# A change to a kernel

A Trainium2 kernel in raw Bass. Each change is traced through the code before it is run; then its result is given, and at the end why.

## The inputs

From the reference program:

~~~python
D_MODEL = 1024
BATCH = 1
SEQ = 128
DEPTH = 1
DEC_BATCH = 1
DEC_SEQ = 512
PAST_LEN = 128
GRID_W = 64
D_CONV = D_MODEL // 2
CONV_GROUPS = 8
CONV_WIDTH = 3
GLA_HEADS = 4
GLA_DV = (D_MODEL - D_CONV) // GLA_HEADS
GLA_DK = GLA_DV // 2
GLA_DK_TOT = GLA_HEADS * GLA_DK
GLA_DV_TOT = GLA_HEADS * GLA_DV
GLA_LOW_RANK = 16
GLA_TAU = 16.0
GLA_CHUNK = 64
N_EXPERTS = 16
EC_CAPACITY_FACTOR = 2
D_EXPERT = 1024
N_MOD = 6
EPS = 1e-6
SPLIT_SIZES = (D_CONV, D_CONV, D_CONV, GLA_DK_TOT, GLA_DK_TOT, GLA_DV_TOT, GLA_DV_TOT, 2 * GLA_LOW_RANK)
P_TOT = 3 * D_CONV + 2 * GLA_DK_TOT + 2 * GLA_DV_TOT + 2 * GLA_LOW_RANK
kernel_name = "hybrid_conv_gla_ec_moe_diffusion_step"
_drawn_inputs = setup_inputs
def setup_inputs(seed: int = 0) -> dict:
    key = jax.random.key(seed)
    ks = jax.random.split(key, 24)
    nrm = lambda k, shape, s: jax.random.normal(k, shape, jnp.float32) * s
    D = D_MODEL
    return {
        "x_prompt": nrm(ks[0], (BATCH, SEQ, D), 1.0),
        "x_sample": nrm(ks[1], (DEC_BATCH, DEC_SEQ, D), 1.0),
        "state_gla_fwd": nrm(ks[2], (DEC_BATCH, DEPTH, GLA_HEADS, GLA_DK, GLA_DV), 0.5),
        "state_gla_bwd": nrm(ks[3], (DEC_BATCH, DEPTH, GLA_HEADS, GLA_DK, GLA_DV), 0.5),
        "c": nrm(ks[4], (DEC_BATCH, D), 1.0),
        "c_ctx": nrm(ks[5], (D,), 1.0),
        "w_mod": nrm(ks[6], (DEPTH, D, N_MOD * D), 0.5 * D ** -0.5),
        "b_mod": nrm(ks[7], (DEPTH, N_MOD * D), 0.02),
        "g_norm1": 1.0 + nrm(ks[8], (DEPTH, D), 0.02),
        "g_norm2": 1.0 + nrm(ks[9], (DEPTH, D), 0.02),
        "w_in": nrm(ks[10], (DEPTH, D, P_TOT), D ** -0.5),
        "w_conv": nrm(ks[11], (DEPTH, CONV_WIDTH, D_CONV), CONV_WIDTH ** -0.5),
        "b_conv": nrm(ks[12], (DEPTH, D_CONV), 0.02),
        "w_a_up_f": nrm(ks[13], (DEPTH, GLA_LOW_RANK, GLA_DK_TOT), GLA_LOW_RANK ** -0.5),
        "b_a_f": 1.0 + nrm(ks[14], (DEPTH, GLA_DK_TOT), 0.5),
        "w_a_up_b": nrm(ks[15], (DEPTH, GLA_LOW_RANK, GLA_DK_TOT), GLA_LOW_RANK ** -0.5),
        "b_a_b": 1.0 + nrm(ks[16], (DEPTH, GLA_DK_TOT), 0.5),
        "g_gla_norm": 1.0 + nrm(ks[17], (DEPTH, GLA_HEADS, GLA_DV), 0.02),
        "w_out": nrm(ks[18], (DEPTH, D, D), D ** -0.5),
        "w_router": nrm(ks[19], (DEPTH, D, N_EXPERTS), D ** -0.5),
        "w_gate": nrm(ks[20], (DEPTH, N_EXPERTS, D, D_EXPERT), D ** -0.5),
        "w_up": nrm(ks[21], (DEPTH, N_EXPERTS, D, D_EXPERT), D ** -0.5),
        "w_down": nrm(ks[22], (DEPTH, N_EXPERTS, D_EXPERT, D), D_EXPERT ** -0.5),
        "g_final": 1.0 + nrm(ks[23], (D,), 0.02),
    }
def setup_inputs(seed=0):
    import zlib
    import numpy as np
    out = dict(_drawn_inputs(seed))
    spreads = {}
    factors = {'state_gla_fwd': 8.0,
     'state_gla_bwd': 8.0,
     'g_norm2': 7.779,
     'b_conv': 8.0,
     'g_gla_norm': 8.0,
     'g_final': 2.898}
    for name, (base, spread) in spreads.items():
        noise = np.random.default_rng([zlib.crc32(name.encode()), seed]).standard_normal(out[name].shape)
        drawn = base * np.exp(spread * noise) if base else spread * noise
        out[name] = __import__('jax').numpy.asarray(drawn.astype(out[name].dtype))
    for name, factor in factors.items():
        out[name] = (out[name] * factor).astype(out[name].dtype)
    return out
~~~

## The kernel

This version passes the check below. Parts that the changes do not touch are left out, as marked.

~~~python
from contextlib import ExitStack
import concourse.bass as bass
from concourse import mybir
F32 = mybir.dt.float32
F32R = mybir.dt.float32r
U32 = mybir.dt.uint32
I32 = mybir.dt.int32
ALU = mybir.AluOpType
ACT = mybir.ActivationFunctionType
AX = mybir.AxisListType
P = 128
D = 1024
KC = D // P
# ... lines 14 to 19 left out
H, DK, DV = 4, 64, 128
# ... lines 21 to 26 left out
SLOTS = CAP_L + CAP_C
# ... lines 28 to 31 left out
R_ALL = 104
# ... lines 33 to 36 left out
SLOT = 4 * D * 4
RING = 229368 // 32 * 32 - RING_SLOTS * SLOT
# ... lines 39 to 41 left out
A_GFIN = A_G2B + 8192
# ... lines 43 to 71 left out
B_ADD = B_GFC + 1024
assert B_ADD + 1024 <= RING and W_XR + 8192 <= RING
PAD = 32
# ... lines 75 to 81 stand in the diff
    jobs += ["xb0", "att0", "att1", "mod8", "xb1", "modT8", "rb", "o0", "att2", "rbT", "o1", "att3", "oT0", "xb2"]
    jobs += ["oT1", "o2", "att4", "xb3", "o3", "oT2", "g1_0", "o4", "oT3", "g1_1", "oT4"]
    jobs += ["wo0", "wo1", "x2T0", "x2T1", "lg0", "wo2", "lg1", "x2T2", "wo3", "lg2", "x2T3", "lg3", "pT", "wo4", "g2_0", "g2_1", "x2T4", "ixT", "lg4", "pTc", "ixTc", "pcT"]
    return jobs
KV_PAIRS = [(0, 7), (1, 6), (2, 5), (3, 4), (8, 9)]
JOBS = first_phase_jobs()
OPENED = ["q0", "q1", "k0"]
LATE = ["wo0", "oT4", "wo1", "x2T0", "wo2", "x2T1", "lg0", "lg1", "wo3", "x2T2", "lg2", "wo4", "x2T3", "lg3", "pT"]
HELD = {"q0": "modT3", "q1": "modT3", "k0": "modT3", "mod5": "la2", "wo4": "pT"}
FORCED = {"g2_0": 2, "g2_1": 1, "x2T4": 2, "ixT": 0, "lg4": 3, "pTc": 1, "ixTc": 3, "pcT": 1}
PAIR, BEFORE = {}, {}
def claims_in_order():
    names = JOBS[:JOBS.index("mod1")] + OPENED
    names += [n for n in JOBS[JOBS.index("mod1"):JOBS.index("wo0")] if n not in OPENED and n not in LATE]
    return names + LATE + JOBS[JOBS.index("wo4") + 1:]
CLAIMS = claims_in_order()
def place_jobs():
    last = [None] * 4
    at = CLAIMS.index
# ... lines 101 to 110 left out
assert sorted(CLAIMS) == sorted(JOBS)
MOD_ORDER = [0, 2, 1, 3, 4, 9, 5, 10, 6, 11, 7, 8]
UNITS = ["mod0", "mod2", "qk", "mod1", "mod3", "v", "mod4", "mod9", "mod5", "xc", "xv", "mod10", "mod6", "og", "mod11",
         "mod7", "xb", "mod8", "wo0", "wo1"]
# ... lines 115 to 126 stand in the diff
    return JOBS.index(name)
def build(nc, x_prompt, x_sample, s_fwd, s_bwd, c, c_ctx, w_mod, b_mod, g_norm1, g_norm2, w_in, w_conv, b_conv,
          w_a_up_f, b_a_f, w_a_up_b, b_a_b, g_gla_norm, w_out, w_router, w_gate, w_up, w_down, g_final,
          y_prompt, y_sample, new_f, new_b):
    ctx = ExitStack()
    with ctx:
        def at(name, offset, shape, dt=F32):
            return nc.alloc_sbuf_tensor_at(name, shape, dt, offset=offset)
        def sem(name):
            return ctx.enter_context(nc.semaphore(name))
# ... lines 137 to 146 left out
        ident = small("ident", [P, P])
        param = small("param", [P, R_ALL + 24])
# ... lines 149 to 185 left out
        p1w = [at(f"p1w{i}", RING + slot * SLOT, [P, KC, 512]) for i, slot in enumerate(P1_SLOTS)]
        p1w.append(at("p1w5", W_HI, [P, KC, 512]))
        p1w.append(at("p1w6", A_X, [P, KC, 512]))
        w_lo = [at(f"w_lo{i}", RING + P1_SLOTS[i] * SLOT, [P, KC, 512], F32R) for i in range(2)]
# ... lines 190 to 209 left out
        param_rows = at("param_rows", A_GFIN + 1024, [R_ALL, P])
        second_rows = at("second_rows", A_GFIN + 1536, [6, 512])
# ... lines 212 to 247 left out
        pairs = [ctx.enter_context(nc.psum_tensor(f"pair{i}", [P, 2 * 512], F32)) for i in range(4)]
        names = """job_done prm_in tail_in decay_in st_in const_ready mask_ready param_ready silu_ready o_root
            silu_zero decay_zero modrow_ready mod_sum mod_ready scale_ready ss_ready root_ready
            xr_ready hT_low hT_high raw_even raw_odd hT_hi_ready hT_ready whi_ready wlo_ready yThi_ready yTlo_ready alow_ready qk_first qk_second abs_ready min_ready softplus_ready cum_ready
# ... lines 252 to 254 left out
            smax_ready probs_ready probsT_ready selr_ready idx_ready wo4_read x2c_ready rootc_ready xrc_ready xs_ctx xTc_done xTp_first xT_first state_out fin_state dve_chain act_chain
# ... lines 256 to 259 left out
        (job_done, prm_in, tail_in, decay_in, st_in, const_ready, mask_ready, param_ready, silu_ready, o_root,
         silu_zero, decay_zero, modrow_ready, mod_sum, mod_ready, scale_ready, ss_ready, root_ready,
         xr_ready, hT_low, hT_high, raw_even, raw_odd, hT_hi_ready, hT_ready, whi_ready, wlo_ready, yThi_ready, yTlo_ready, alow_ready, qk_first, qk_second, abs_ready, min_ready, softplus_ready, cum_ready,
# ... lines 263 to 265 left out
         exp_ready, smax_ready, probs_ready, probsT_ready, selr_ready, idx_ready, wo4_read, x2c_ready, rootc_ready, xrc_ready, xs_ctx, xTc_done, xTp_first, xT_first, state_out, fin_state, dve_chain,
         act_chain, pool_chain, gu_used, dl_done, d_used, xTp_done, xT_lat, xT_ctx, xT_zero, gul_done, silu_lat, silu_ctx,
         act_l_ready, act_c_ready, aTp_l, aTp_c, aT_ready, aTc_ready, yl_ready, yc_ready, yl_added, yc_added, sums_in,
         left_in, last_added, last_ready, last_sq, last_sum, last_root, last_out, tables_ready, pad_ready,
         fss_ready, froot_ready, gfin_in, fin_ready, fin_out, fin_out_c, finv_ready, fin_scaled, fin_pool) = [sem(n) for n in names]
        x_in = [sem(f"x_in{t}") for t in range(NT)]
        sums_back = [sem(f"sums_back{t}") for t in range(NT)]
        p1_full = [sem(f"p1_full{i}") for i in range(7)]
# ... lines 274 to 280 stand in the diff
        for t in range(NT):
            read_by[f"xT{t}"] = [(hT_low, t + 1), (hT_high, t + 1)]
            read_by[f"v{t}"] = [(v_sb_ready, t + 1)]
            read_by[f"att{t}"] = [(att_ready, 2 * (t + 1))]
            read_by[f"o{t}"] = [(o_sq, t + 1), (o_norm, t + 1)]
            read_by[f"oT{t}"] = [(yb_ready, t + 1)]
            read_by[f"wo{t}"] = [(wo_read, 2 * t + 2)]
            read_by[f"x2T{t}"] = [(h2_low, t + 1), (h2_high, t + 1)]
            read_by[f"lg{t}"] = [(lg_ready, t + 1)]
        read_by["wo4"] = [(wo4_read, 2)]
        read_by["rb"] = [(rb_ready, 1)]
        read_by["rbT"] = [(rbT_ready, 1)]
        read_by["pTc"] = [(probsT_ready, 2)]
        read_by["ixT"] = [(idx_ready, 1)]
        read_by["ixTc"] = [(idx_ready, 2)]
        read_by["pcT"] = [(idx_ready, 3)]
        for i, n in enumerate(("q0", "q1", "k0", "k1")):
            read_by[n] = [(qk_first, i + 1), (qk_second, i + 1)]
        for h in range(H):
            read_by[f"la{h}"] = [(abs_ready, h + 1), (min_ready, h + 1)]
            read_by[f"ks{h}"] = [(ksT_ready, h + 1)]
# ... lines 302 to 313 left out
        def rounded(unit):
            return wo_hi[int(unit[2])] if unit[:2] == "wo" else w_hi
        def tile(t):
            return slice(t * P, (t + 1) * P)
        def tokens_raw(k):
            return raw[k // (KC // 2)][:, k % (KC // 2), :]
        def claim(pe, name):
            if BEFORE[name]:
                for signal, value in read_by[BEFORE[name]]:
                    pe.wait_ge(signal, value)
            return pairs[PAIR[name]]
# ... lines 325 to 327 left out
        def result(eng, name):
            eng.wait_ge(job_done, job(name) + 1)
            return pairs[PAIR[name]]
# ... lines 331 to 338 left out
        def in_fours(rows):
            return rows.rearrange("p (j q) -> p j q", j=4)
# ... lines 341 to 345 left out
        def _(sp):
            def load_unit(n):
                name = UNITS[n]
                place, turns = unit_place(name)
                if turns:
                    last = max(i for i in range(n) if PLACES[i] == place)
                    sp.wait_ge(job_done, job(last_job(UNITS[last])) + 1)
                if name.startswith("mod"):
                    src = w_mod[0, :, 512 * int(name[3:]):512 * (int(name[3:]) + 1)]
                elif name.startswith("wo"):
# ... lines 356 to 362 stand in the diff
            sp.dma_start(param_rows[R_BA:R_BA + H, 0:DK], b_a_f[0].rearrange("(h d) -> h d", d=DK)).then_inc(prm_in, 16)
            sp.dma_start(param_rows[R_BA:R_BA + H, DK:P], b_a_b[0].rearrange("(h d) -> h d", d=DK)).then_inc(prm_in, 16)
            for t in range(NT):
                src = x_sample[0, tile(t), :] if t < NT - 1 else x_prompt[0]
# ... lines 367 to 372 stand in the diff
            for r in range(0, P, 2 * LR):
                sp.dma_start(w_decay[r:r + LR, :, 0:DK], w_a_up_f[0].rearrange("r (h d) -> r h d", d=DK)
                             ).then_inc(decay_in, 16)
                sp.dma_start(w_decay[r + LR:r + 2 * LR, :, DK:P], w_a_up_b[0].rearrange("r (h d) -> r h d", d=DK)
# ... lines 377 to 382 stand in the diff
            for n in range(UNITS.index("mod4"), UNITS.index("xb")):
                load_unit(n)
# ... lines 385 to 387 left out
            for n in range(UNITS.index("xb"), UNITS.index("wo1")):
# ... lines 389 to 392 left out
            load_unit(UNITS.index("wo1"))
            sp.wait_ge(job_done, job("o4") + 1)
            for t in range(NT):
                src = x_sample[0, tile(t), :] if t < NT - 1 else x_prompt[0]
                sp.dma_start(x_sb[:, t, :], src).then_inc(x_in[t], 16)
            def load_rows(n):
# ... lines 399 to 401 left out
                src = w[0, e, half * 512:(half + 1) * 512, :]
                sp.dma_start(ring[n % TURNS].rearrange("p k n -> p (k n)"), src.rearrange("(p k) n -> p (k n)", p=P)
# ... lines 404 to 447 left out
        def _(pool):
# ... lines 449 to 557 left out
        def _(act):
# ... lines 559 to 564 left out
            for r0, src in (
                (R_BMOD, b_mod[0].rearrange("(r p) -> r p", p=P)),
                (R_G1, g_norm1[0].rearrange("(r p) -> r p", p=P)),
                (R_G2, g_norm2[0].rearrange("(r p) -> r p", p=P)),
                (R_CONV, w_conv[0].rearrange("w (r p) -> (w r) p", p=P)),
# ... lines 570 to 577 stand in the diff
                         param[:, R_C:R_C + 2 * KC].rearrange("p (v k) -> p v k", v=2), ACT.Silu
                         ).then_inc(silu_ready, 1)
            act.wait_ge(const_ready, 1)
            a.activation(smax[:, 0, 0:1], one_col[:, 0:1], ACT.Sqrt)
            def mod_row(u):
                pp = result(act, f"mod{u}")
                i = MOD_ORDER.index(u)
                if i >= 2:
                    act.wait_ge(job_done, job(f"modT{MOD_ORDER[i - 2]}") + 1)
                a.activation(mod_rows[:, i % 2, :], pp[:, 0:512], ACT.Copy).then_inc(modrow_ready, 1)
# ... lines 588 to 597 left out
            for t in range(NT):
                pp = result(act, f"xT{t}")
                a.activation(raw[0][:, :, tile(t)], pp[:, 0:512].rearrange("p (k n) -> p k n", n=P), ACT.Copy
                             ).then_inc(hT_low, 1)
# ... lines 602 to 616 stand in the diff
                                       scale=scale1[:, k, v:v + 1])
                ins.then_inc(raw_odd, 1)
            def tokens_hi(k):
                act.wait_ge(raw_odd if k % 2 else raw_even, k // 2 + 1)
# ... lines 621 to 644 stand in the diff
                    ins = a.activation(split(dst[d * DK:(d + 1) * DK, 2 * int(name[1]), :]), halves(pp[0:DK, :]), ACT.Copy)
                ins.then_inc(qk_first, 1)
            def decay(h):
                pp = result(act, f"la{h}")
                if h:
                    act.wait_ge(ks_ready, h)
                a.activation(split(work_b[:, :]), halves(pp), ACT.Abs, bias=param[:, R_BA + h:R_BA + h + 1]
# ... lines 652 to 662 left out
            def ks_turn(h):
                pp = result(act, f"ks{h}")
                a.activation(ksT[:, :, h, :], pp[:, 0:T].rearrange("p (t n) -> p t n", n=P), ACT.Copy
                             ).then_inc(ksT_ready, 1)
            def values(t):
                pp = result(act, f"v{t}")
                a.activation(v_sb[:, t, :], pp[:, 0:512], ACT.Copy).then_inc(v_sb_ready, 1)
            def conv_input(j):
                pp = result(act, f"xc{j}")
                a.activation(split(u_sb[:, j, :]), halves(pp), ACT.Copy).then_inc(xc_ready, 1)
# ... lines 673 to 702 left out
            def centre_tap(j):
                act.wait_ge(u_ready, j + 1)
                a.activation(yT[:, j, :], u_sb[:, j, :], ACT.Identity,
                             scale=param[:, R_CONV + CH + j:R_CONV + CH + j + 1],
                             bias=param[:, R_BCONV + j:R_BCONV + j + 1]).then_inc(conv_mid, 1)
# ... lines 708 to 723 left out
            def gate_row(name, v, dst, ready):
                pp = result(act, name)
                a.activation(dst[:, v, :], pp[:, :], ACT.Copy).then_inc(ready, 1)
            def key_values(i):
                pp = result(act, f"kv{i}")
                for half, n in enumerate(KV_PAIRS[i]):
                    f_dst = final_state[0:DK] if n == NCH - 1 else None if n == NCH_LAT - 1 else states[0:DK, n + 1]
                    b_dst = final_state[DK:P] if n == NCH_LAT else None if n == 0 else states[DK:P, n - 1]
                    src = pp[:, 512 * half:512 * half + 512].rearrange("p (h n) -> p h n", h=H)
# ... lines 733 to 762 left out
            def mixed_hi(t):
# ... lines 764 to 766 left out
                a.activation(yT_hi[:, t % 2, :, :], yT[:, :, tile(t)], ACT.Copy).then_inc(yThi_ready, 1)
# ... lines 768 to 791 left out
            def h2_turn(t, half=0):
# ... lines 793 to 795 left out
                rows = slice(KC // 2 * half, KC // 2 * half + KC // 2)
                a.activation(h2T[t % 2][:, rows, :], pp[:, 512 * half:512 * half + 512].rearrange("p (k n) -> p k n", n=P),
                             ACT.Copy).then_inc((h2_low, h2_high)[half], 1)
# ... lines 799 to 807 left out
            def ctx_half(half):
# ... lines 809 to 811 left out
                a.activation(xr[:, 0, cols], pp[:, cols], ACT.Copy).then_inc(wo4_read, 1)
# ... lines 813 to 851 left out
            def expert(e, k):
# ... lines 853 to 861 left out
                else:
# ... lines 863 to 867 left out
                    for t in (0, 1, 4):
                        act.wait_ge(*((fin_ready, t + 1) if t < 3 else (fin_pool, 2)))
                        a.activation(x_sb[:, t, :], x_sb[:, t, :], ACT.Copy, scale=rms[:, 5, t:t + 1]).then_inc(fin_scaled, 1)
# ... lines 871 to 875 left out
            for kind, (y, left) in enumerate(((y_l, left_l), (y_c, left_c))):
# ... lines 877 to 883 left out
        def _(dve):
            v = nc.vector
            steps = [0]
            def link(ins):
                steps[0] += 1
# ... lines 889 to 895 stand in the diff
                                            op0=ALU.mult, op1=ALU.mult))
                link(v.scalar_tensor_tensor(out=r[:, 4, cols], in0=mean, scalar=EPS, in1=r[:, 4, cols],
# ... lines 898 to 925 left out
            def modulation(u):
                pp = result(dve, f"modT{u}")
                src = pp[:, 0:512].rearrange("p (j g r) -> p j r g", j=4, g=4)[:, :, 0:2, :]
                cols = slice(4 * u, 4 * u + 4)
                v.tensor_reduce(mod[:, cols, :], src, AX.X, ALU.add).then_inc(mod_sum, 1)
                dve.wait_ge(mod_sum, MOD_ORDER.index(u) + 1)
                bias = second[:, u - 6, :] if 6 <= u < 10 else param[:, R_BMOD + 4 * u:R_BMOD + 4 * u + 4]
                v.tensor_tensor(mod[:, cols, :], mod[:, cols, :], bias.unsqueeze(2).to_broadcast([P, 4, 2]),
                                ALU.add).then_inc(mod_ready, 1)
            def scales(dst, chunk, g_row, u, lo, hi):
                dve.wait_ge(mod_ready, u)
                v.scalar_tensor_tensor(out=dst[:, lo:hi, :], in0=mod[:, chunk + lo:chunk + hi, :], scalar=1.0,
                                       in1=param[:, g_row + lo:g_row + hi].unsqueeze(2).to_broadcast([P, hi - lo, 2]),
                                       op0=ALU.add, op1=ALU.mult).then_inc(scale_ready, 1)
            dve.wait_ge(root_ready, 1)
            inverse_of(rms, slice(0, NT), EPS)
            for t in range(NT):
                v.tensor_scalar(xn[:, t, :], x_sb[:, t, :], rms[:, 5, t:t + 1], None, ALU.mult).then_inc(xr_ready, 1)
            for t in range(NT):
                pp = result(dve, f"xT{t}")
                v.tensor_copy(raw[1][:, :, tile(t)], pp[:, 512:1024].rearrange("p (k n) -> p k n", n=P)
                              ).then_inc(hT_high, 1)
            dve.wait_ge(param_ready, 1)
            modulation(0)
            modulation(2)
            splits = [0]
# ... lines 952 to 961 stand in the diff
            dve.wait_ge(hT_high, NT)
            def modulated(k):
                for i, cols in enumerate((slice(0, T_LAT), slice(T_LAT, T))):
# ... lines 965 to 967 left out
            def tokens_lo(k):
                dve.wait_ge(hT_hi_ready, k + 1)
# ... lines 970 to 992 stand in the diff
                    ins = v.tensor_copy(split(dst[d * DK:(d + 1) * DK, 2 * int(name[1]) + 1, :]), halves(pp[DK:P, :]))
                ins.then_inc(qk_second, 1)
            def decay(h):
                pp = result(dve, f"la{h}")
                dve.wait_ge(abs_ready, h + 1)
                v.tensor_scalar(split(work_a[:, :]), halves(pp), param[:, R_BA + h:R_BA + h + 1], 0.0,
# ... lines 999 to 1001 left out
                link(v.tensor_tensor(work_a[:, :], work_a[:, :], work_b[:, :], ALU.subtract))
# ... lines 1003 to 1015 left out
                v.tensor_tensor(chunks(work_a[DK:P, :]),
                                work_b[DK:P, 0:T:C].unsqueeze(2).to_broadcast([DK, NCH, C]),
                                chunks(work_b[DK:P, :]), ALU.subtract).then_inc(diff_ready, 1)
# ... lines 1019 to 1025 left out
            split_lo("v", 0)
            q_k("q1", qd)
            split_lo("v", 1)
            q_k("k0", kd)
            split_lo("v", 2)
            pp = result(dve, "alow")
            v.tensor_copy(split(a_lowT[:, :]), halves(pp)).then_inc(alow_ready, 1)
            q_k("k1", kd)
            split_lo("v", 3)
            dve.wait_ge(mask_ready, 4)
            decay(0)
# ... lines 1037 to 1042 stand in the diff
            split_lo("xc", 3)
            decay(2)
            split_lo("xv", 0)
            split_lo("xv", 1)
            modulation(5)
            split_lo("xv", 2)
            split_lo("xv", 3)
            modulation(10)
            def gated_input(j):
                pp = result(dve, f"xv{j}")
# ... lines 1053 to 1055 left out
            def side_taps(j):
                dve.wait_ge(conv_mid, j + 1)
                w0 = param[:, R_CONV + j:R_CONV + j + 1]
                w2 = param[:, R_CONV + 2 * CH + j:R_CONV + 2 * CH + j + 1]
# ... lines 1060 to 1093 left out
            def state(n, d):
                rows = slice(0, DK) if d == 0 else slice(DK, P)
# ... lines 1096 to 1160 left out
            def mixed_lo(t):
                dve.wait_ge(yThi_ready, t + 1)
                v.tensor_tensor(yT_lo[:, :, tile(t)], yT[:, :, tile(t)], yT_hi[:, t % 2, :, :].bitcast(F32),
                                ALU.subtract).then_inc(yTlo_ready, 1)
# ... lines 1165 to 1176 left out
            for half in range(2):
                rows = slice(4 * half, 4 * half + 4)
# ... lines 1179 to 1194 left out
            split_lo("wo0", 2)
# ... lines 1196 to 1198 left out
            split_lo("wo0", 3)
# ... lines 1200 to 1205 left out
            for j in range(4):
                split_lo("wo1", j)
            gated(4)
# ... lines 1209 to 1215 stand in the diff
            ins.then_inc(wscaled_ready, 1)
            def high_chunks(t):
                pp = result(dve, f"x2T{t}")
# ... lines 1219 to 1222 left out
            def router_row(t):
                pp = result(dve, f"lg{t}")
                v.scalar_tensor_tensor(out=logits[:, t, :], in0=pp[:, 0:E], scalar=rms[:, 5, t:t + 1],
                                       in1=shift_rows[:, vec(t), :], op0=ALU.mult, op1=ALU.add).then_inc(lg_ready, 1)
            for t in range(NT - 1):
# ... lines 1228 to 1231 left out
                for half in range(2):
                    cols = slice(512 * half, 512 * half + 512)
# ... lines 1234 to 1250 left out
            def softmax(lo, hi, turn):
# ... lines 1252 to 1257 left out
                dve.wait_ge(exp_ready, turn)
# ... lines 1259 to 1264 left out
                if turn == 1:
                    v.tensor_copy(probs_half[:, :], pp[0:48, 0:2 * P]).then_inc(probsT_ready, 1)
                else:
                    v.tensor_copy(probsT[:, lo * P:hi * P], pp[0:E, 0:P]).then_inc(probsT_ready, 1)
                dve.wait_ge(probsT_ready, turn)
# ... lines 1270 to 1324 left out
            def tokens(e, k):
# ... lines 1326 to 1328 left out
                src = pairs[2][:, :].rearrange("p (b n) -> p b n", b=2)[:, :, 0:4 * SLOTS].rearrange(
# ... lines 1330 to 1332 left out
                v.tensor_tensor(dst, src, by(scale2[:, :, 1:2]), ALU.mult).then_inc(xT_ctx, 1)
# ... lines 1334 to 1406 left out
            for b in range(2):
                v.tensor_copy(add_l[64 * b:64 * b + 64, :].rearrange("p (c n) -> p c n", c=2),
                              ident[64 * b:64 * b + 64, 64 * b:64 * b + 64].unsqueeze(1).to_broadcast([64, 2, 64]))
            for b in range(4):
                v.tensor_copy(add_c[32 * b:32 * b + 32, :].rearrange("p (c n) -> p c n", c=4),
                              ident[32 * b:32 * b + 32, 32 * b:32 * b + 32].unsqueeze(1).to_broadcast([32, 4, 32]))
# ... lines 1413 to 1421 left out
        @block.tensor
        def _(pe):
# ... lines 1424 to 1430 stand in the diff
                assert JOBS[done[0]] == name, (JOBS[done[0]], name)
# ... lines 1432 to 1444 stand in the diff
                pp = claim(pe, f"mod{u}")
                for k in range(KC):
                    g = 32 * (k % 4)
                    ins = mm(pp[g:g + 32, 0:512], silu_c[:, k, :], w[:, k, :], start=k < 4, stop=k >= 4)
                end(ins, f"mod{u}")
            def mod_turn(u):
                i = MOD_ORDER.index(u)
                pe.wait_ge(modrow_ready, i + 1)
                pp = claim(pe, f"modT{u}")
                for j in range(4):
                    cols = slice(j, 512, 4) if 6 <= u < 10 else tile(j)
                    ins = turn(pp[:, tile(j)], mod_rows[:, i % 2, cols], ident[:, :])
                end(ins, f"modT{u}")
            def turn_tile(t):
                pe.wait_ge(*((x2_ready, 2 * t + 2) if t < NT - 1 else (x2c_ready, 2)))
# ... lines 1460 to 1466 stand in the diff
                end(ins, "rb")
            def shift_spread():
                pe.wait_ge(rb_ready, 1)
                pp = claim(pe, "rbT")
                for i in range(2):
                    ins = mm(pp[:, i * E:(i + 1) * E], ident[0:2, i:i + 1].to_broadcast([2, P]), shifted[:, :],
                             start=True, stop=True)
                end(ins, "rbT")
            def fours(k):
                return slice(512 * (k // 4) + k % 4, 512 * (k // 4) + 512, 4)
            def turn_rows(name, ready, rows, part=tile):
                pe.wait_ge(xr_ready, ready)
                pp = claim(pe, name)
                for k in range(KC):
                    ins = turn(pp[:, tile(k)], rows[:, part(k)], ident[:, :])
                end(ins, name)
            def passes(w_hi_part, w_lo_part, tokens_hi_part, tokens_lo_part):
                return ((w_hi_part, tokens_hi_part), (w_hi_part, tokens_lo_part), (w_lo_part, tokens_hi_part))
            def project(name, unit, j):
                pe.wait_ge(wlo_ready, SPLITS.index((unit, j)) + 1)
                pp = claim(pe, name)
                end(project_rows(pp, unit, j, range(KC)), name)
            def project_rows(pp, unit, j, rows):
                lo = w_lo[unit_place(unit)[0]]
                for k in rows:
                    for i, (w, h) in enumerate(passes(w_hi[:, k, tile(j)], lo[:, k, tile(j)], hT_hi[:, k, :],
                                                      hT_lo[:, k, :])):
                        for s in range(2):
                            ins = mm(pp[:, s * 512:s * 512 + HALF], w, h[:, s * HALF:(s + 1) * HALF],
                                     start=k == 0 and i == 0, stop=k == KC - 1 and i == 2)
                return ins
            def low_rank():
                pe.wait_ge(tail_in, 16)
                pp = claim(pe, "alow")
                for s in range(2):
                    tok = slice(s * HALF, (s + 1) * HALF)
                    for k in range(KC):
                        g = 32 * (k % 4)
                        ins = mm(pp[g:g + 32, s * 512:s * 512 + HALF], w_tail[:, k, :], tokens_raw(k)[:, tok],
                                 start=k < 4, stop=k >= 4)
# ... lines 1507 to 1513 stand in the diff
                             start=True, stop=True)
                end(ins, f"la{h}")
            def values(t):
                lo = w_lo[unit_place("v")[0]]
                pp = claim(pe, f"v{t}")
                for s in range(2):
                    pe.wait_ge(wlo_ready, SPLITS.index(("v", 2 * s + 1)) + 1)
                    cols = slice(256 * s, 256 * s + 256)
                    for k in range(KC):
                        for i, (w, h) in enumerate(passes(w_hi[:, k, cols], lo[:, k, cols],
                                                          hT_hi[:, k, tile(t)], hT_lo[:, k, tile(t)])):
                            ins = mm(pp[:, cols], h, w, start=k == 0 and i == 0, stop=k == KC - 1 and i == 2)
                end(ins, f"v{t}")
            def turn_ks(h):
                pe.wait_ge(ks_ready, h + 1)
                pp = claim(pe, f"ks{h}")
                for t in range(NT):
                    ins = turn(pp[:, tile(t)], ks_row[:, h % 2, tile(t)], ident[:, :])
                end(ins, f"ks{h}")
            turn_params()
            pe.wait_ge(ss_ready, 3)
            for _ in range(14):
                mm(pairs[PAIR["xT2"]][:, 0:P], ident[:, :], ident[:, :], start=True, stop=True)
            for t in range(NT):
                turn_rows(f"xT{t}", t + 1, xn[:, t])
            mod_products(0)
# ... lines 1540 to 1567 stand in the diff
            project("k1", "qk", 3)
            log_decay(0)
            values(0)
            values(1)
            log_decay(1)
            mod_products(4)
            values(2)
            mod_products(9)
# ... lines 1576 to 1581 stand in the diff
            mod_turn(9)
            log_decay(2)
            project("xc0", "xc", 0)
# ... lines 1585 to 1600 left out
            def key_values(i):
                pp = claim(pe, f"kv{i}")
# ... lines 1603 to 1680 left out
            def output_projection(t, half, rows=range(KC)):
                pe.wait_ge(yTlo_ready, t + 1)
                pe.wait_ge(wlo_ready, SPLITS.index((f"wo{half}", 3)) + 1)
# ... lines 1684 to 1722 left out
            def turn_probs(name, turns, tiles):
                pe.wait_ge(probs_ready, turns)
# ... lines 1725 to 1731 left out
            def turn_indices(name, turns):
                pe.wait_ge(selr_ready, turns)
# ... lines 1734 to 1876 left out
def kernel(**inputs):
# ... lines 1878 to 1882 left out
    for name in _INS:
        a = np.ascontiguousarray(inputs[name])
        arrays[f"in_{name}"] = a
        args.append(nc.dram_tensor(f"in_{name}", a.shape, mybir.dt.from_np(a.dtype), kind="ExternalInput").ap())
    for i, shape in enumerate(_OUTS):
        args.append(nc.dram_tensor(f"out_{i}", shape, F32, kind="ExternalOutput").ap())
# ... lines 1889 to 1891 left out
~~~

## The check

Each version is built for the chip and then run in the instruction-level simulator with its race detector on. The run must end, and the outputs must be finite and agree with the reference within bounds. A version can fail by a data race, a semaphore race, a deadlock, NaN or inf, wrong values, a read of memory that it has not written, or a refusal by the build. The simulator fills memory that was never written with NaN and refuses most reads of bytes that still belong to an earlier tile.

## Change 1, to the kernel above

~~~diff
--- before.py
+++ after.py
@@ -75,7 +75,7 @@
 def first_phase_jobs():
     jobs = ["prm"] + [f"xT{t}" for t in range(NT)] + ["mod0", "mod2", "modT0", "modT2"]
     jobs += ["mod1", "mod3", "modT1", "modT3", "q0", "q1", "k0", "alow", "k1", "la0"]
-    jobs += ["v0", "v1", "la1", "mod4", "v2", "mod9", "v3", "v4", "mod5", "ks0", "ks1", "modT4", "modT9", "la2"]
+    jobs += ["v0", "v1", "la1", "mod4", "v2", "mod9", "v3", "v4", "mod5", "prm2", "ks0", "ks1", "modT4", "modT9", "la2"]
     jobs += ["xc0", "xc1", "modT5", "xc2", "mod10", "xc3", "ks2", "modT10"]
     jobs += ["xv0", "la3", "xv1", "mod6", "xv2", "modT6", "xv3", "mod11", "ks3"]
     jobs += ["og0", "modT11", "mod7", "kv0", "kv1", "og1", "kv2", "kv3", "og2", "modT7", "kv4", "og3"]
@@ -115,12 +115,17 @@
 PLACES = [2, 5, 0, 1, 4, 1, 6, 0, 6, 0, 1, 6, 6, 0, 6, 1, 1, 0, 0, 1]
 IN_COLS = {"xb": 0, "xc": 512, "xv": 1024, "qk": 1536, "v": 2048, "og": 2560}
 CHUNK_UNITS = ["qk", "v", "xc", "xv", "og", "xb"]
-SPLITS = [(name, j) for name in CHUNK_UNITS + ["wo0", "wo1"] for j in range(4)]
+QK_PARTS = {"qk0": slice(0, KC // 2), "qk1": slice(KC // 2, KC)}
+SPLITS = [(part, j) for part in QK_PARTS for j in range(3)] + [("qk", 3)]
+SPLITS += [(name, j) for name in CHUNK_UNITS[1:] + ["wo0", "wo1"] for j in range(4)]
 CHUNK_JOBS = {"qk": ("q0", "q1", "k0", "k1"), "v": ("v4",) * 4,
               **{name: tuple(f"{name}{j}" for j in range(4)) for name in ("xc", "xv", "xb", "og")}}
 def unit_place(name):
     n = UNITS.index(name)
     return PLACES[n], PLACES[:n].count(PLACES[n])
+def loads_of(unit):
+    place, turns = unit_place(unit)
+    return turns + 1 + (place == unit_place("qk")[0])
 def last_job(unit):
     return CHUNK_JOBS[unit][3] if unit in CHUNK_JOBS else "wo4" if unit[:2] == "wo" else unit
 def job(name):
@@ -274,7 +279,7 @@
         w_full = [sem(f"w_full{i}") for i in range(TURNS)]
         xs_full = [sem(f"xs_full{i}") for i in range(2)]
         hn_out = [sem(f"hn_out{i}") for i in range(2)]
-        read_by = {"prm": [(param_ready, 1)], "alow": [(alow_ready, 1)], "pT": [(probsT_ready, 1)]}
+        read_by = {"prm": [(param_ready, 1)], "prm2": [(param_ready, 2)], "alow": [(alow_ready, 1)], "pT": [(probsT_ready, 1)]}
         for i, u in enumerate(MOD_ORDER):
             read_by[f"mod{u}"] = [(modrow_ready, i + 1)]
             read_by[f"modT{u}"] = [(mod_sum, i + 1)]
@@ -356,7 +361,8 @@
                     src = w_out[0, :, 512 * int(name[2:]):512 * (int(name[2:]) + 1)]
                 else:
                     src = w_in[0, :, IN_COLS[name]:IN_COLS[name] + 512]
-                sp.dma_start(p1w[place][:, :, :], src.rearrange("(k p) n -> p k n", p=P)).then_inc(p1_full[place], 16)
+                rows = QK_PARTS["qk0"] if name == "qk" else slice(0, KC)
+                sp.dma_start(p1w[place][:, rows, :], src.rearrange("(k p) n -> p k n", p=P)[:, rows, :]).then_inc(p1_full[place], 16)
             sp.dma_start(param_rows[R_C:R_C + KC, :], c[0].rearrange("(r p) -> r p", p=P)).then_inc(prm_in, 16)
             sp.dma_start(param_rows[R_C + KC:R_C + 2 * KC, :], c_ctx.rearrange("(r p) -> r p", p=P)).then_inc(prm_in, 16)
             sp.dma_start(param_rows[R_GLA:R_GLA + H, :], g_gla_norm[0]).then_inc(prm_in, 16)
@@ -367,6 +373,10 @@
                 sp.dma_start(x_sb[:, t, :], src).then_inc(x_in[t], 16)
             for n in range(UNITS.index("v")):
                 load_unit(n)
+            place, rows = unit_place("qk")[0], QK_PARTS["qk1"]
+            sp.dma_start(p1w[place][:, rows, :],
+                         w_in[0, :, IN_COLS["qk"]:IN_COLS["qk"] + 512].rearrange("(k p) n -> p k n", p=P)[:, rows, :]
+                         ).then_inc(p1_full[place], 16)
             sp.dma_start(w_tail[:, :, :], w_in[0, :, P_TOT - 2 * LR:].rearrange("(k p) n -> p k n", p=P)
                          ).then_inc(tail_in, 16)
             sp.wait_ge(decay_zero, 1)
@@ -377,6 +387,8 @@
                              ).then_inc(decay_in, 16)
             sp.dma_start(w_router_sb.rearrange("p (h j) n -> p h (j n)", h=2),
                          w_router[0].rearrange("(h p j) n -> p h (j n)", p=P, j=4)).then_inc(decay_in, 16)
+            sp.dma_start(second_rows[0:4, :], b_mod[0, 512 * 6:512 * 10].rearrange("(u n) -> u n", n=512)).then_inc(decay_in, 16)
+            sp.dma_start(second_rows[4:6, :], g_norm2[0].rearrange("(u n) -> u n", n=512)).then_inc(decay_in, 16)
             load_unit(UNITS.index("v"))
             sp.wait_ge(ss_ready, NT)
             sp.wait_ge(xr_ready, NT)
@@ -570,8 +582,6 @@
                 (R_BCONV, b_conv[0].rearrange("(r p) -> r p", p=P)),
             ):
                 act.dma_start(param_rows[r0:r0 + src.shape[0], :], src).then_inc(prm_in, 16)
-            act.dma_start(second_rows[0:4, :], b_mod[0, 512 * 6:512 * 10].rearrange("(u n) -> u n", n=512)).then_inc(prm_in, 16)
-            act.dma_start(second_rows[4:6, :], g_norm2[0].rearrange("(u n) -> u n", n=512)).then_inc(prm_in, 16)
             act.wait_ge(param_ready, 1)
             act.wait_ge(silu_zero, 1)
             a.activation(silu_c[:, :, 0:2].rearrange("p k v -> p v k"),
@@ -602,15 +612,18 @@
             mod_row(0)
             mod_row(2)
             def split_hi(name, j):
+                rows = QK_PARTS[name] if name in QK_PARTS else slice(0, KC)
+                loads = 1 if name == "qk0" else loads_of(name[:2] if name in QK_PARTS else name)
+                name = "qk" if name in QK_PARTS else name
                 place, turns = unit_place(name)
-                act.wait_ge(p1_full[place], 16 * (turns + 1))
+                act.wait_ge(p1_full[place], 16 * loads)
                 if name[:2] == "wo":
                     act.wait_ge(job_done, job(f"xb{j}" if name == "wo0" else "xb3") + 1)
                 elif name == "qk":
                     act.wait_ge(job_done, job("mod2") + 1)
                 else:
                     act.wait_ge(job_done, job(CHUNK_JOBS[CHUNK_UNITS[CHUNK_UNITS.index(name) - 1]][j]) + 1)
-                a.activation(rounded(name)[:, :, tile(j)], p1w[place][:, :, tile(j)], ACT.Copy).then_inc(whi_ready, 1)
+                a.activation(rounded(name)[:, rows, tile(j)], p1w[place][:, rows, tile(j)], ACT.Copy).then_inc(whi_ready, 1)
             def modulated(k):
                 for v, cols in enumerate((slice(0, T_LAT), slice(T_LAT, T))):
                     ins = a.activation(tokens_raw(k)[:, cols], tokens_raw(k)[:, cols], ACT.Identity, bias=mod[:, k, v:v + 1],
@@ -621,24 +634,26 @@
                 a.activation(hT_hi[:, k, :], tokens_raw(k), ACT.Copy).then_inc(hT_hi_ready, 1)
             act.wait_ge(hT_low, NT)
             act.wait_ge(hT_high, NT)
+            split_hi("qk0", 0)
+            split_hi("qk0", 1)
             act.wait_ge(scale_ready, 1)
             modulated(1)
             tokens_hi(0)
-            split_hi("qk", 0)
             tokens_hi(1)
-            split_hi("qk", 1)
-            split_hi("qk", 2)
+            split_hi("qk0", 2)
             modulated(3)
             tokens_hi(2)
             tokens_hi(3)
             mod_row(1)
-            split_hi("qk", 3)
             mod_row(3)
+            for j in range(3):
+                split_hi("qk1", j)
             act.wait_ge(scale_ready, 2)
             for k in (4, 6):
                 modulated(k + 1)
                 tokens_hi(k)
                 tokens_hi(k + 1)
+            split_hi("qk", 3)
             def q_k(name, dst):
                 pp = result(act, name)
                 for d in range(2):
@@ -889,7 +904,7 @@
                 ins.then_inc(dve_chain, 1)
                 dve.wait_ge(dve_chain, steps[0])
             pp = result(dve, "prm")
-            v.tensor_copy(param[:, :], pp[:, 0:R_ALL + 24]).then_inc(param_ready, 1)
+            v.tensor_copy(param[:, 0:R_ALL], pp[:, 0:R_ALL]).then_inc(param_ready, 1)
             def inverse_after(r, cols, mean, ready=None):
                 link(v.reciprocal(r[:, 3, cols], r[:, 2, cols]))
                 link(v.scalar_tensor_tensor(out=r[:, 4, cols], in0=r[:, 3, cols], scalar=-0.5, in1=r[:, 3, cols],
@@ -952,10 +967,12 @@
             def split_lo(name, j):
                 assert SPLITS[splits[0]] == (name, j)
                 splits[0] += 1
+                rows = QK_PARTS[name] if name in QK_PARTS else slice(0, KC)
+                name = "qk" if name in QK_PARTS else name
                 place = unit_place(name)[0]
                 dve.wait_ge(whi_ready, splits[0])
-                v.tensor_tensor(w_lo[place][:, :, tile(j)], p1w[place][:, :, tile(j)],
-                                rounded(name)[:, :, tile(j)].bitcast(F32), ALU.subtract).then_inc(wlo_ready, 1)
+                v.tensor_tensor(w_lo[place][:, rows, tile(j)], p1w[place][:, rows, tile(j)],
+                                rounded(name)[:, rows, tile(j)].bitcast(F32), ALU.subtract).then_inc(wlo_ready, 1)
             scales(scale1, KC, R_G1, 2, 0, KC // 2)
             dve.wait_ge(scale_ready, 1)
             dve.wait_ge(hT_low, NT)
@@ -970,23 +987,28 @@
                 v.tensor_tensor(hT_lo[:, k, :], tokens_raw(k), hT_hi[:, k, :].bitcast(F32), ALU.subtract
                                 ).then_inc(hT_ready, 1)
             modulated(0)
+            split_lo("qk0", 0)
+            tokens_lo(0)
+            split_lo("qk0", 1)
+            tokens_lo(1)
             modulated(2)
-            tokens_lo(0)
-            split_lo("qk", 0)
-            tokens_lo(1)
-            split_lo("qk", 1)
-            split_lo("qk", 2)
+            split_lo("qk0", 2)
             tokens_lo(2)
             tokens_lo(3)
-            split_lo("qk", 3)
             modulation(1)
             modulation(3)
             scales(scale1, KC, R_G1, 4, KC // 2, KC)
             dve.wait_ge(scale_ready, 2)
             modulated(4)
+            split_lo("qk1", 0)
+            tokens_lo(4)
+            split_lo("qk1", 1)
+            split_lo("qk1", 2)
             modulated(6)
-            for k in range(4, KC):
-                tokens_lo(k)
+            tokens_lo(5)
+            tokens_lo(6)
+            tokens_lo(7)
+            split_lo("qk", 3)
             def q_k(name, dst):
                 pp = result(dve, name)
                 for d in range(2):
@@ -1037,6 +1059,9 @@
             decay(1)
             split_lo("xc", 0)
             split_lo("xc", 1)
+            pp = result(dve, "prm2")
+            v.tensor_copy(param[:, R_ALL:R_ALL + 24], pp[:, 0:24]).then_inc(param_ready, 1)
+            dve.wait_ge(param_ready, 2)
             modulation(4)
             modulation(9)
             split_lo("xc", 2)
@@ -1209,7 +1234,7 @@
             dve.wait_ge(g1_ready, 2)
             dve.wait_ge(job_done, job("oT4") + 1)
             dve.wait_ge(scale_ready, 3)
-            dve.wait_ge(decay_in, 144)
+            dve.wait_ge(decay_in, 176)
             for i in range(2):
                 ins = v.tensor_tensor(w_scaled[:, :, i, :], w_router_sb[:, :, :],
                                       scale2[:, :, i:i + 1].to_broadcast([P, KC, E]), ALU.mult)
@@ -1424,7 +1449,7 @@
             mm, turn = nc.tensor.matmul, nc.tensor.transpose
             def unit_wait(name):
                 place, turns = unit_place(name)
-                pe.wait_ge(p1_full[place], 16 * (turns + 1))
+                pe.wait_ge(p1_full[place], 16 * loads_of(name))
                 return p1w[place]
             done = [0]
             def end(ins, name):
@@ -1432,13 +1457,16 @@
                 done[0] += 1
                 ins.then_inc(job_done, 1)
             def turn_params():
-                pe.wait_ge(prm_in, 192)
+                pe.wait_ge(prm_in, 160)
                 pe.wait_ge(const_ready, 1)
                 pp = claim(pe, "prm")
-                turn(pp[:, 0:R_ALL], param_rows[:, :], ident[0:R_ALL, 0:R_ALL])
+                end(turn(pp[:, 0:R_ALL], param_rows[:, :], ident[0:R_ALL, 0:R_ALL]), "prm")
+            def turn_second_params():
+                pe.wait_ge(decay_in, 176)
+                pp = claim(pe, "prm2")
                 for j in range(4):
-                    ins = turn(pp[:, R_ALL + 6 * j:R_ALL + 6 * j + 6], second_rows[:, j:512:4], ident[0:6, 0:6])
-                end(ins, "prm")
+                    ins = turn(pp[:, 6 * j:6 * j + 6], second_rows[:, j:512:4], ident[0:6, 0:6])
+                end(ins, "prm2")
             def mod_products(u):
                 w = unit_wait(f"mod{u}")
                 pe.wait_ge(silu_ready, 1)
@@ -1460,7 +1488,7 @@
                 turn_rows(f"x2T{t}", NT, x_sb[:, t], fours)
             def shift_products():
                 pe.wait_ge(mod_ready, 10)
-                pe.wait_ge(decay_in, 144)
+                pe.wait_ge(decay_in, 176)
                 pp = claim(pe, "rb")
                 for k in range(KC):
                     ins = mm(pp[0:2, 0:E], mod[:, 3 * KC + k, :], w_router_sb[:, k, :], start=k == 0, stop=k == KC - 1)
@@ -1507,7 +1535,7 @@
                 end(ins, "alow")
             def log_decay(h):
                 pe.wait_ge(alow_ready, 1)
-                pe.wait_ge(decay_in, 144)
+                pe.wait_ge(decay_in, 176)
                 pp = claim(pe, f"la{h}")
                 for s in range(2):
                     ins = mm(pp[:, s * 512:s * 512 + HALF], w_decay[:, h, :], a_lowT[:, s * HALF:(s + 1) * HALF],
@@ -1540,28 +1568,29 @@
             mod_products(2)
             mod_turn(0)
             mod_turn(2)
-            opened = []
-            for j, name in enumerate(OPENED):
-                opened.append(claim(pe, name))
-                pe.wait_ge(wlo_ready, SPLITS.index(("qk", j)) + 1)
-                for k in range(2):
-                    pe.wait_ge(hT_ready, k + 1)
-                    project_rows(opened[j], "qk", j, (k,))
+            opened = [claim(pe, name) for name in OPENED]
+            for _ in range(14):
+                mm(opened[0][:, 0:P], ident[:, :], ident[:, :], start=True, stop=True)
+            def opened_rows(j, k):
+                pe.wait_ge(wlo_ready, SPLITS.index((("qk0", "qk1")[k // 4], j)) + 1)
+                pe.wait_ge(hT_ready, k + 1)
+                return project_rows(opened[j], "qk", j, (k,))
+            opened_rows(0, 0)
+            opened_rows(1, 0)
             mod_products(1)
-            pe.wait_ge(hT_ready, 3)
-            project_rows(opened[0], "qk", 0, (2,))
+            opened_rows(0, 1)
+            opened_rows(1, 1)
+            opened_rows(2, 0)
+            opened_rows(2, 1)
             mod_products(3)
-            project_rows(opened[1], "qk", 1, (2,))
+            opened_rows(0, 2)
             mod_turn(1)
+            opened_rows(1, 2)
             mod_turn(3)
-            project_rows(opened[2], "qk", 2, (2,))
-            pe.wait_ge(hT_ready, 4)
-            for j in range(3):
-                project_rows(opened[j], "qk", j, (3,))
-            for k in range(4, KC):
-                pe.wait_ge(hT_ready, k + 1)
+            opened_rows(2, 2)
+            for k in range(3, KC):
                 for j, name in enumerate(OPENED):
-                    ins = project_rows(opened[j], "qk", j, (k,))
+                    ins = opened_rows(j, k)
                     if k == KC - 1:
                         end(ins, name)
             low_rank()
@@ -1576,6 +1605,7 @@
             values(3)
             values(4)
             mod_products(5)
+            turn_second_params()
             turn_ks(0)
             turn_ks(1)
             mod_turn(4)
~~~

### Trace

1. The hunks, in order.
- JOBS gains `prm2` after `mod5`, which reshapes the computed PSUM pair placement.
- SPLITS divides `qk` columns 0–2 into `qk0` (rows 0–3) and `qk1` (rows 4–7). `("qk",3)` stays whole, and `loads_of` adds one load on qk's place.
- `read_by` gains `prm2: (param_ready, 2)`.
- `load_unit("qk")` loads rows 0–3 only. A second DMA after `mod3` loads rows 4–7, and both increment `p1_full[place]`.
- The two `second_rows` DMAs move from ACT/`prm_in` to SP/`decay_in`.
- `split_hi` and `split_lo` take rows, and the ACT and DVE orders change.
- DVE copies `param` in two parts.
- Waits on `decay_in` go from 144 to 176, and `prm_in` from 192 to 160.
- PE gets `turn_second_params`, early claims, 14 warm-up matmuls and a new order of opened rows.

2. Counts on the parameter semaphores. The loop `for r in range(0, P, 2 * LR)` with LR = 16 makes 4 trips of two DMAs. With the router load that is 9 DMAs, or 144. Two more give 11 × 16 = 176, matching `pe.wait_ge(decay_in, 176)`. `prm_in` loses two of twelve, leaving 160. Both waits are for the full total, so every DMA on each semaphore has landed. These counts close.

3. Is the second part of `param` read before it is written? `modulation(u)` uses `second[:, u - 6, :]` for u in 6..9. The first such call in DVE order is `modulation(9)`, after the copy from `prm2` and `dve.wait_ge(param_ready, 2)`. `modulation(0)`, `(2)`, `(1)`, `(3)` and `(4)` use the R_BMOD columns, below R_ALL. The transpose output is `[128, 6]` from `second_rows[:, j:512:4]`, which is `[6, 128]`, with a 6 by 6 identity: shapes agree. Whether other uses of the bytes at `A_GFIN + 1536` begin earlier than the later read lies in omitted lines.

4. Job order on PE: `mod_products(5)`, `turn_second_params()`, `turn_ks(0)` matches JOBS. Could `prm2` wait on itself? DVE reaches `result(dve, "prm2")` after `decay(1)` and two xc splits, whose ACT halves wait on `v4`; that job precedes `prm2` on PE. The reader of `mod5` waits for `modT4`, a later job, but HELD keeps mod5 against `la2`. `place_jobs` is left out, so `prm2`'s pair cannot be formed; nothing printed shows a cycle.

5. Order of splits. ACT issues qk0 0,1,2, then qk1 0,1,2, then qk 3. DVE issues the same order, equal to SPLITS and enforced by its assert. PE waits `SPLITS.index((("qk0","qk1")[k // 4], j)) + 1`: 1 to 3 for rows 0–3, 4 to 6 for rows 4–7, and 7 for `k1`. These agree.

6. Is there a cycle among ACT, DVE and PE?
- First trips: ACT performs qk0 0 and 1 after `mod2`. DVE does `modulated(0)`, split 0, then `tokens_lo(0)`, which needs `tokens_hi(0)`; ACT reaches that through `scale_ready` 1, which is already given. PE rows (0,0) and (1,0) need wlo 2 and hT 1, and then `mod1` runs.
- Middle: ACT `tokens_hi(2)` needs the second even chunk. DVE `modulated(2)` follows only `tokens_lo(1)`, which needs nothing later. `mod3` needs wlo 3 and hT 2. ACT `mod_row(1)`, `mod_row(3)` and PE `mod_turn` release DVE `modulation(1)` and `(3)`.
- Last: DVE `tokens_lo(4)` precedes `modulated(6)`, while ACT `tokens_hi(4)` needs only `modulated(4)`. `tokens_hi(6)` then finds `modulated(6)` issued without needing `tokens_lo(5)`. No cycle appears.

7. Warm-up matmuls write `opened[0][:, 0:P]` with start and stop. The later `project_rows` at k = 0, i = 0 uses `start=True` over 320 columns. The Trainium skill's PSUM page says such a first matmul overwrites and clears only bits, and matmuls complete in program order, so q0 is not polluted. Claims precede both.

8. Counts on `p1_full[0]`. `PLACES[2]` is 0, so qk lives in place 0. The two halves give 32 altogether. `mod9` has turns 1, so `loads_of` is 3 and the wait is 48. `xc` is 64, `og` 80, `mod8` 96 and `wo0` 112. Places other than 0 keep turns + 1; `v` in place 1 waits 32. Numerically the totals match.

9. The intermediate value needs testing. `split_hi("qk0", j)` sets `loads = 1` and does `act.wait_ge(p1_full[place], 16 * loads)`, that is `p1_full[0] >= 16`. Which increments can meet it? SP issues, with `.then_inc(p1_full[place], 16)`, the rows 0–3 DMA at n = 2. It then issues mod1 (place 1, turns 0) and mod3 (place 4, turns 0). Neither enters `if turns:`, so no wait is made. Immediately afterwards comes the rows 4–7 DMA, with `.then_inc(p1_full[place], 16)` on the same semaphore.

10. Does anything order the second increment after the ACT wait, or after the first DMA's completion? Between the two issues SP has no wait. Can one queue supply the order? The Trainium skill's page on DMA says completion is not FIFO per issuing engine: each participating SDMA engine posts its own +1. It states that two DMAs in flight sharing one semaphore let a wait for the first pass before the first has landed. Both transfers here have 128 partitions outermost, so k may be 16. Ten engines finished with the first and six already finished with both would be enough for an intermediate sum of 16 or more, while some partitions of rows 0–3 are still missing.

11. Could the other ACT condition close it? `elif name == "qk"` also waits for `job("mod2")`, which depends on p1_full of places 2 and 5 and on silu. It says nothing of place 0. `hT_low` and `hT_high` depend on x loads only. So neither rows 0–3 nor the increment of rows 4–7 is ordered with this wait.

12. Contrast with the other loads on `p1_full`: `load_unit` with `turns` waits on `job_done` of the place's last user, so before the change only one DMA was in flight per semaphore at any wait. The later `qk1` wait of 32 is the full total and closes; only the three waits of 16 are open. If the order were lost in fact, the same wait would also leave `p1w[0][:, 0:4, :]` racing with its reader.

13. Weighing. The waits of 16 on `p1_full[0]` can be met by increments of either half, on every schedule in which SP issues both ahead. That is a property of the program rather than of timing, and it is met at the first `split_hi("qk0", 0)`. The unknown placement of `prm2` and the lifetime of `second_rows` are lesser, unseen risks. The forecast is a semaphore race on `p1_full[0]`.

Verdict before the run: it fails with a semaphore race (chance of passing: 12 in 100).

### Result

The version failed with a semaphore race.

~~~text
SemaphoreRace: Activation (I-810) waits for semaphore $236 p1_full0 >= 16, which can be met by SP (I-177) (incremented it to 16) and also by SP (I-180) (incremented it to 32): on hardware the wait may pass after either.
~~~

## Trying a fix

Steps 9 and 10 found it: I-177 and I-180 are the two `qk` halves, raising `p1_full0` to 16 and 32 around I-810. Each half needs its own semaphore. `PLACES` never names place 3, so `p1_full[3]` can likely serve without a new allocation.

~~~diff
--- before.py
+++ after.py
@@ -126,5 +126,5 @@
 def loads_of(unit):
     place, turns = unit_place(unit)
-    return turns + 1 + (place == unit_place("qk")[0])
+    return turns + 1
 def last_job(unit):
     return CHUNK_JOBS[unit][3] if unit in CHUNK_JOBS else "wo4" if unit[:2] == "wo" else unit
@@ -377,5 +377,5 @@
             sp.dma_start(p1w[place][:, rows, :],
                          w_in[0, :, IN_COLS["qk"]:IN_COLS["qk"] + 512].rearrange("(k p) n -> p k n", p=P)[:, rows, :]
-                         ).then_inc(p1_full[place], 16)
+                         ).then_inc(p1_full[3], 16)
             sp.dma_start(w_tail[:, :, :], w_in[0, :, P_TOT - 2 * LR:].rearrange("(k p) n -> p k n", p=P)
                          ).then_inc(tail_in, 16)
@@ -614,5 +614,7 @@
             def split_hi(name, j):
                 rows = QK_PARTS[name] if name in QK_PARTS else slice(0, KC)
-                loads = 1 if name == "qk0" else loads_of(name[:2] if name in QK_PARTS else name)
+                loads = loads_of("qk" if name in QK_PARTS else name)
+                if name in ("qk1", "qk"):
+                    act.wait_ge(p1_full[3], 16)
                 name = "qk" if name in QK_PARTS else name
                 place, turns = unit_place(name)
~~~

`p1_full[0]` now receives 16 from rows 0–3 alone; its next load, `mod9`, waits for `k1`, which follows every `qk` split. Its total is 32 there, matching `loads_of`. `qk1` and `qk` column 3 also wait for `p1_full[3]`, raised once. Left-out uses of that semaphore, the pair of `prm2` and the bytes of `second_rows` remain unseen risks, since the race may have hidden a later fault; passing is still the likelier result. Chance of passing: 77 in 100.

The patched version passed the check.

The run bears out the cause: with the halves on separate semaphores the race is gone and no other fault shows, though the patched version was not run on a chip. It is a cure, and keeps the early rows 0–3; a unit later put in place 3 would have to count this load on that place's semaphore.

"Each half needs its own semaphore" is too strong: `qk0` waiting for 32 would also do, losing that overlap. That `p1_full[3]` is free in left-out lines was presumed.

## Why change 1 failed

The deciding rule comes from the message and from the Trainium skill's DMA page: while two DMAs on one semaphore are in flight, a count below their total identifies neither.

Before the change, one DMA loaded all of `qk`, and each later load of its place waited for `job_done` of the last user.

A chip would be harmed: ACT could round, and PE multiply, weights of rows 0–3 that have not landed.

The trace in hindsight. The forecast was right, and by the right cause. Steps 9 and 10 decided it.

Step 11 is false where it says that `hT_low` and `hT_high` "depend on x loads only": PE runs `turn_params()`, with its wait on `prm_in`, before the `xT` transposes. Its conclusion stands, since none of those loads is in place 0.

The patched version keeps the `prm2` job and the moved `second_rows` loads, so the doubts of steps 3 and 4, which rested on left-out lines, are settled for the simulator.

To carry over. Where two DMAs raise one semaphore, as when one load is split, check every wait below their total: unless the second issue is ordered after that wait, or after the first DMA's completion, the partial count can be met by either DMA.
